# A change to a kernel

A Trainium2 kernel in Tile for eight cores. Each change is traced through the code before it is run; then its result is given, and at the end why.

## The inputs

From the reference program:

~~~python
D_MODEL = 2048
BATCH = 1
SEQ = 256
DEPTH = 1
MEM_LEN = 256
D_MIX = D_MODEL
POOL_WIDTH = D_MIX // 4
POOL_WINDOWS = (2, 4, 8, 16)
POOL_GROUPS = len(POOL_WINDOWS)
POOL_GROUP_DIM = POOL_WIDTH // POOL_GROUPS
MLA_V_DIM = 128
MLA_HEADS = (D_MIX // 2) // MLA_V_DIM
MLA_NOPE_DIM = 128
MLA_ROPE_DIM = 64
MLA_QK_DIM = MLA_NOPE_DIM + MLA_ROPE_DIM
Q_LORA_RANK = 512
KV_LORA_RANK = 256
X_HEADS = 4
X_WIDTH = D_MIX // 4
X_HEAD_DIM = X_WIDTH // X_HEADS
D_FF = 5632
CONV_WIDTH = 3
ROPE_THETA = 10000.0
NORM_EPS = 1e-6
Q_BLOCK = 128
IN_COLS = POOL_WIDTH + Q_LORA_RANK + KV_LORA_RANK + MLA_ROPE_DIM + X_WIDTH
IN_SPLITS = (
    POOL_WIDTH,
    POOL_WIDTH + Q_LORA_RANK,
    POOL_WIDTH + Q_LORA_RANK + KV_LORA_RANK,
    POOL_WIDTH + Q_LORA_RANK + KV_LORA_RANK + MLA_ROPE_DIM,
)
kernel_name = "hybrid_pool_mla_memxattn_convglu"
_drawn_inputs = setup_float32
def setup_float32(seed: int = 0) -> dict:
    key = jax.random.key(0)
    ks = jax.random.split(key, 24)
    f32 = jnp.float32
    L = DEPTH
    def nrm(k, shape, scale):
        return jax.random.normal(k, shape, f32) * scale
    def gain(k, n):
        return 1.0 + 0.02 * jax.random.normal(k, (L, n), f32)
    return {
        "x": nrm(ks[0], (BATCH, SEQ, D_MODEL), 1.0),
        "mem": nrm(ks[1], (BATCH, MEM_LEN, D_MODEL), 1.0),
        "g_mix": gain(ks[2], D_MODEL),
        "w_in": nrm(ks[3], (L, D_MODEL, IN_COLS), D_MODEL ** -0.5),
        "g_q_lat": gain(ks[4], Q_LORA_RANK),
        "w_q_up": nrm(ks[5], (L, Q_LORA_RANK, MLA_HEADS * MLA_QK_DIM), Q_LORA_RANK ** -0.5),
        "g_kv_lat": gain(ks[6], KV_LORA_RANK),
        "w_kv_up": nrm(ks[7], (L, KV_LORA_RANK, MLA_HEADS * (MLA_NOPE_DIM + MLA_V_DIM)), KV_LORA_RANK ** -0.5),
        "g_q_mla": gain(ks[8], MLA_QK_DIM),
        "g_k_mla": gain(ks[9], MLA_QK_DIM),
        "w_pool": nrm(ks[10], (L, POOL_GROUPS, POOL_GROUP_DIM, POOL_GROUP_DIM), POOL_GROUP_DIM ** -0.5),
        "pool_scale": 1.0 + 0.1 * jax.random.normal(ks[11], (L, POOL_WIDTH), f32),
        "g_mem": gain(ks[12], D_MODEL),
        "w_mem_kv": nrm(ks[13], (L, D_MODEL, 2 * X_WIDTH), D_MODEL ** -0.5),
        "g_q_x": gain(ks[14], X_HEAD_DIM),
        "g_k_x": gain(ks[15], X_HEAD_DIM),
        "w_o": nrm(ks[16], (L, D_MIX, D_MODEL), D_MIX ** -0.5),
        "g_ffn": gain(ks[17], D_MODEL),
        "w_gate": nrm(ks[18], (L, D_MODEL, D_FF), D_MODEL ** -0.5),
        "w_up": nrm(ks[19], (L, D_MODEL, D_FF), D_MODEL ** -0.5),
        "conv_w": nrm(ks[20], (L, CONV_WIDTH, D_FF), CONV_WIDTH ** -0.5),
        "conv_b": nrm(ks[21], (L, D_FF), 0.01),
        "w_down": nrm(ks[22], (L, D_FF, D_MODEL), D_FF ** -0.5),
    }
def setup_float32(seed=0):
    import zlib
    import numpy as np
    out = dict(_drawn_inputs(seed))
    spreads = {}
    factors = {'g_mix': 5.477,
     'g_q_lat': 8.0,
     'g_kv_lat': 8.0,
     'g_q_mla': 8.0,
     'g_k_mla': 8.0,
     'g_mem': 8.0,
     'g_q_x': 8.0,
     'g_k_x': 8.0,
     'g_ffn': 4.067,
     'conv_b': 26.708}
    for name, (base, spread) in spreads.items():
        noise = np.random.default_rng([zlib.crc32(name.encode()), seed]).standard_normal(out[name].shape)
        drawn = base * np.exp(spread * noise) if base else spread * noise
        out[name] = __import__('jax').numpy.asarray(drawn.astype(out[name].dtype))
    for name, factor in factors.items():
        out[name] = (out[name] * factor).astype(out[name].dtype)
    return out
def setup_inputs():
    return {k: jnp.asarray(v).astype(jnp.bfloat16) for k, v in setup_float32(0).items()}
~~~

## The kernel

This version passes the check below. Parts that the changes do not touch are left out, as marked.

~~~python
import contextlib
import math
import numpy as np
import ml_dtypes
import concourse.bass as bass
from concourse import mybir
ACT = mybir.ActivationFunctionType
ALU = mybir.AluOpType
AX = mybir.AxisListType
BF = mybir.dt.bfloat16
# ... lines 11 to 16 stand in the diff
    return {
        "w_in": (None, None, a),
        "w_q_up": (None, None, a),
        "w_kv_up": (None, None, a),
        "w_pool": (None, ("core_a", "core_b"), None, "hbm"),
        "pool_scale": (None, a),
        "w_mem_kv": (None, None, a),
        "w_o": (None, None, a),
        "g_ffn": (None, a),
        "w_gate": (None, None, a),
        "w_up": (None, None, a),
        "conv_w": (None, None, a),
        "conv_b": (None, a),
        "w_down": (None, None, a),
    }
def _constants():
    bf = ml_dtypes.bfloat16
    tok = np.arange(256)
    band = np.zeros((4, 256, 256), np.float64)
    for g, w in enumerate((2, 4, 8, 16)):
        for t in range(256):
            lo = max(0, t - w + 1)
            band[g, lo : t + 1, t] += 1.0 / min(t + 1, w)
            band[g, t, t] -= 1.0
# ... lines 41 to 48 left out
    ident = np.eye(128)
    q = np.arange(128)
    mask = np.where(q[None, :] <= q[:, None], 0.0, -1e30)
    cb = np.concatenate([ident, mask], 1)
    iskey = np.array([1.0, 1.0, 0.0, 0.0]).reshape(4, 1, 1) * np.ones((4, 128, 1))
    flag = np.concatenate([iskey, 1.0 - iskey], 2).astype(np.float32)
    band = band.reshape(4, 128, 512)
    return (
# ... lines 57 to 59 left out
        np.ascontiguousarray(cb).astype(bf),
        flag,
    )
def kernel(tc, ins, outs):
# ... lines 64 to 69 left out
    cb_d = nc.inline_tensor(cb_np, "cb_const")
    I = {k: (v[0] if k not in ("w_pool",) else v[0, 0]) for k, v in ins.items()}
    out = outs[0][0]
    with tc.sbuf_pool(name="w", bufs=1) as W, tc.psum_pool(name="ps", bufs=1) as PS:
        nsm = [0]
        early = contextlib.ExitStack()
        EP = early.enter_context(tc.sbuf_pool(name="early", bufs=1))
        def T(shape, dt, name):
            return W.tile(shape, dt, name=name)
        def col(name=None):
            nsm[0] += 1
            return W.tile([128, 1], F32, name=name or f"col{nsm[0]}")
        nc.scalar.preload_act_table_set("natural_log_exp_and_others")
        nhalf = W.tile([128, 4], F32, name="nhalf")
        nc.gpsimd.memset(nhalf[:], -0.5)
        consts = {}
        def const(v):
            if v not in consts:
                consts[v] = W.tile([128, 1], F32, name=f"const{len(consts)}")
                nc.gpsimd.memset(consts[v][:], v)
            return consts[v][:]
        def rsqrt(dst, src, scale, bias):
            nsm[0] += 1
            ln = W.tile([128, src.shape[-1]], F32, name=f"ln{nsm[0]}")
            nc.scalar.activation(
                ln[:], src, ACT.Ln, scale=scale, bias=const(bias) if isinstance(bias, float) else bias
            )
            nc.scalar.activation(dst, ln[:], ACT.Exp, scale=-0.5)
            return ln
        def pst(name, dt=F32):
            return PS.tile([128, 512 if dt == F32 else 1024], dt, tag="t", bufs=4, name=name)
        def psb(name):
            return PS.tile([128, 512], F32, tag="b", bufs=4, name=name)[:, 0:256]
        x_n = EP.tile([128, 2, 2048], BF, name="x_n")
        m_n = EP.tile([128, 2, 2048], BF, name="m_n")
        w_in = EP.tile([128, 16, 232], BF, name="w_in_s")
        cb = T([128, 256], BF, "cb")
        ident = cb[:, 0:128]
        maskb = cb[:, 128:256]
        idh = T([128, 128], F16, "idh")
        gm2 = T([128, 2, 16], BF, "gm2")
        z = T([128, 2, 8, 232], F16, "z")
        z_mine = T([128, 2, 232], F16, "z_mine")
        mkv = T([128, 8, 256], F16, "mkv")
        mkv_mine = T([128, 2, 128], F16, "mkv_mine")
        yA = T([128, 8, 256], BF, "yA")
        yA_mine = T([128, 256], BF, "yA_mine")
        yB = T([128, 8, 256], BF, "yB")
        yB_mine = T([128, 256], BF, "yB_mine")
        hT = [T([128, 8, 256], BF, f"hT{j}") for j in range(2)]
        h_mine = [T([128, 256], BF, f"h_mine{j}") for j in range(2)]
        st = T([128, 8, 2], F32, "st")
        st_mine = T([128, 2], F32, "st_mine")
        aT = [T([128, 8, 256], BF, f"aT{i}") for i in range(5)]
        a_mine = [T([128, 256], BF, f"a_mine{i}") for i in range(6)]
        aT5 = T([128, 4, 256], BF, "aT5")
        oT = hT
        o_mine = [T([128, 256], BF, f"o_mine{t}") for t in range(2)]
# ... lines 128 to 134 stand in the diff
                inc = cc.remote_dma_broadcast_einops(dst, src, remote_sem=s, repeat=repeat, sizes=sizes)
                cc.wait_inc(s, inc, acquire=[acquire])
            def gate(dma, after):
                tc.add_manual_dep(
                    dma.ins, after.ins.name,
                    mybir.DependencyInfo(mybir.DependencyClass.Sync, mybir.DependencyReason.DATA),
                    reason="keep the DMA queues free for the exchange",
                )
            ld = nc.sync.dma_start
# ... lines 144 to 151 stand in the diff
            ld(out=w_in[:, 8:16, :], in_=w_inv[:, 8:16, :])
            ld(out=gm2[:, 1, :], in_=I["g_mem"].rearrange("(p k) -> p k", k=16))
            w_mem = EP.tile([128, 16, 128], BF, name="w_mem")
            ld(out=w_mem[:], in_=I["w_mem_kv"].rearrange("(p k) c -> p k c", k=16))
            ld(out=m_n[:, 0, :], in_=I["mem"][0:128, :])
            gkl = T([128, 2], BF, "gkl")
            ld(out=gkl[:], in_=I["g_kv_lat"].rearrange("(p k) -> p k", k=2))
            wkv = T([128, 2, 256], BF, "wkv")
            ld(out=wkv[:], in_=I["w_kv_up"].rearrange("(p k) c -> p k c", k=2))
            ld(out=m_n[:, 1, :], in_=I["mem"][128:256, :])
            pid_sp = nc.sync.partition_id()
            h_sp = pid_sp // 2
            flag = T([128, 2], F32, "flag")
            ld(out=flag[:], in_=flag_d[bass.ds(h_sp, 1), :, :].rearrange("o p c -> (o p) c"))
            ld(out=stg[44:45, :], in_=ins["g_q_mla"][:, 0:128])
            ld(out=stg[45:46, :], in_=ins["g_k_mla"][:, 0:128])
            ld(out=stg[51:52, 0:64], in_=ins["g_q_mla"][:, 128:192])
            ld(out=stg[51:52, 64:96], in_=ins["g_q_mla"][:, 160:192])
            ld(out=stg[51:52, 96:128], in_=ins["g_q_mla"][:, 128:160])
            ld(out=stg[46:47, :], in_=ins["g_q_x"][:, :])
            ld(out=stg[47:48, :], in_=ins["g_k_x"][:, :])
            pid_pe = nc.tensor.partition_id()
            h_pe = pid_pe // 2
            v_pe = h_pe * 256 + 1024 + (pid_pe % 2) * 64
            onesb = T([128, 1], BF, "onesb")
            nc.gpsimd.memset(onesb[:], 1.0)
            onesf = T([128, 128], F32, "onesf")
            nc.gpsimd.memset(onesf[:], 1.0)
            warm = T([128, 128], BF, "warm")
            nc.vector.memset(warm[:], 0.0)
            pw = psb("pw")
            for n in range(24):
                nc.tensor.matmul(pw[:, 0:128], warm[:], warm[:], start=True, stop=True)
            def transposed(xn, t, nm, gain=None):
                xT = EP.tile([128, 16, 128], BF if gain is None else F16, tag="xT", bufs=2, name=f"{nm}T{t}")
                for half in range(2):
                    ps = pst(f"{nm}tp{t}{half}", BF)
                    for k in range(8):
                        nc.tensor.transpose(ps[:, k * 128 : k * 128 + 128], xn[:, t, half * 8 + k :: 16], ident)
                    hk = slice(half * 8, half * 8 + 8)
                    src = ps.rearrange("p (k t) -> p k t", k=8)
                    if gain is not None:
                        nc.vector.tensor_tensor(
                            xT[:, hk, :], src, gain[:, hk].unsqueeze(2).broadcast_to([128, 8, 128]), ALU.mult
                        )
                    elif half == 0:
                        nc.vector.tensor_copy(xT[:, hk, :], src)
# ... lines 199 to 204 stand in the diff
                ms = col()
                nc.scalar.activation(scr[:], x_n[:, t, :], ACT.Square, scale=16.0 / math.sqrt(2048.0), accum_out=ms[:])
                rs = col()
                rsqrt(rs[:], ms[:], 1.0, 256.0 * EPS)
                rss.append(rs)
# ... lines 210 to 223 stand in the diff
            ldz(wq[:], I["w_q_up"].rearrange("(p k) c -> p k c", k=4))
            gql = T([128, 4], BF, "gql")
            ldz(gql[:], I["g_q_lat"].rearrange("(p k) -> p k", k=4))
            nat = T([128, 2, 2, 64], F16, "nat")
            ldz(nat[:], nat_d[:, :, :, :])
            band = T([128, 512], F16, "band")
            ldz(band[:], band_d[bass.ds(h_sp, 1), :, :].rearrange("o p c -> (o p) c"))
            gkr = T([128, 64], BF, "gkr")
            ldz(gkr[:], ins["g_k_mla"][:, 128:192].broadcast_to([128, 64]))
            cst = T([128, 256], F16, "cst")
            ldz(cst[:], cst_d[:, :])
            ldz(stg[50:51, 0:64], ins["pool_scale"][:, :])
            wpool = T([128, 64], BF, "wpool")
            ldz(wpool[:], I["w_pool"])
            ldz(stg[48:50, :], I["g_ffn"].rearrange("(j p) -> j p", p=128))
            cw = I["conv_w"].rearrange("j c -> (j c)")
            ldz(stg[0:33, 0:64], cw.rearrange("(r c) -> r c", c=64))
            ldz(stg[0:32, 64:128], cw[64:2112].rearrange("(r c) -> r c", c=64))
            ldz(stg[33:44, 0:64], I["conv_b"].rearrange("(r c) -> r c", c=64))
# ... lines 243 to 285 stand in the diff
                for s, nm in ((0, "w_gate"), (1, "w_up")):
# ... lines 287 to 294 stand in the diff
            wqs = T([128, 4, 256], F16, "wqs")
            for k in range(4):
                nc.vector.tensor_scalar(wqs[:, k, 0:192], wq[:, k, :], gql[:, k : k + 1], None, ALU.mult)
            nc.gpsimd.tensor_scalar(wqs[:, :, 192:224], wqs[:, :, 160:192], -1.0, None, ALU.mult)
            nc.gpsimd.tensor_copy(wqs[:, :, 224:256], wqs[:, :, 128:160])
            cg = T([128, 2, 2, 64], F32, "cg")
            nc.gpsimd.tensor_tensor(cg[:], nat[:], gkr[:].unsqueeze(1).unsqueeze(1).broadcast_to([128, 2, 2, 64]), ALU.mult)
            stT = T([128, 52], F32, "stT")
            gqk = col("gqk")
            ggx = col("ggx")
            csg = T([128, 256], F32, "csg")
            def vectors():
                pstg = pst("pstg", BF)
                nc.tensor.transpose(pstg[:, 0:52], stg[0:52, :], cb[0:52, 0:52])
                nc.vector.tensor_copy(stT[:], pstg[:, 0:52])
                nc.vector.tensor_scalar(gqk[:], stT[:, 44:45], stT[:, 45:46], 0.0625, ALU.mult, ALU.mult)
                nc.vector.tensor_tensor(ggx[:], stT[:, 46:47], stT[:, 47:48], ALU.mult)
                nc.vector.tensor_scalar(csg[:], cst[:], stT[:, 51:52], 0.0625, ALU.mult, ALU.mult)
            zf = z.rearrange("p t r c -> p t (r c)")
            qT = T([128, 2, 256], F16, "qT")
            kT = T([128, 2, 256], F16, "kT")
            v_s = T([128, 2, 128], F16, "v_s")
            S192 = 1.0 / math.sqrt(192.0)
            D = [dict() for _ in range(2)]
            def scr2(name):
                return W.tile([128, 512], BF, tag="scr2", bufs=4, name=name)
            def mla_lat(t):
                d, zt = D[t], zf[:, t, :]
                ps = pst(f"ztp{t}", F16)
                for k in range(2):
                    nc.tensor.transpose(ps[:, k * 128 : k * 128 + 128], zt[:, 1024 + k : 1280 : 2], idh[:])
                for k in range(4):
                    nc.tensor.transpose(ps[:, 256 + k * 128 : 384 + k * 128], zt[:, 512 + k : 1024 : 4], idh[:])
                lat = T([128, 6, 128], F16, f"lat{t}")
                nc.vector.tensor_copy(lat[:, 0:2, :], ps[:, 0:256].rearrange("p (k t) -> p k t", k=2))
                msk = col()
                nc.scalar.activation(scr2(f"sk{t}")[:, 0:256], zt[:, 1024:1280], ACT.Square, scale=1.0 / 16.0, accum_out=msk[:])
                nc.vector.tensor_copy(lat[:, 2:6, :], ps[:, 256:768].rearrange("p (k t) -> p k t", k=4))
                msr = col()
                nc.scalar.activation(scr2(f"sr{t}")[:, 0:64], zt[:, 1280:1344], ACT.Square, scale=16.0 * S192, accum_out=msr[:])
                d["skv"], d["ask"], a, d["rea"] = col(), col(), col(), col()
                ln = rsqrt(d["skv"][:], msk[:], 1.0, EPS / 256.0)
                nc.scalar.activation(d["ask"][:], ln[:], ACT.Exp, scale=0.5)
                nc.vector.tensor_scalar(a[:], msk[:], EPS / 256.0, None, ALU.add)
                nc.vector.tensor_scalar(d["rea"][:], msr[:], EPS, a[:], ALU.add, ALU.mult)
                kr = zt[:, 1280:1344]
                ta = T([128, 64], F32, f"ta{t}")
                tb = T([128, 64], F32, f"tb{t}")
                nc.gpsimd.tensor_tensor(ta[:], kr, cg[:, t, 0, :], ALU.mult)
                nc.gpsimd.tensor_tensor(tb[:], kr, cg[:, t, 1, :], ALU.mult)
                kro = d["kro"] = T([128, 64], F32, f"kro{t}")
                nc.gpsimd.tensor_tensor(kro[:, 0:32], ta[:, 0:32], tb[:, 32:64], ALU.subtract)
                nc.gpsimd.tensor_tensor(kro[:, 32:64], ta[:, 32:64], tb[:, 0:32], ALU.add)
                d["lat"] = lat
            def mla_up(t):
                d, zt, lat = D[t], zf[:, t, :], D[t]["lat"]
                pkv = d["pkv"] = psb(f"pkv{t}")
                for k in range(2):
# ... lines 353 to 366 stand in the diff
                        nc.tensor.matmul(
                            pq[:, s * 128 : s * 128 + 128], wqs[:, k, s * 128 : s * 128 + 128], lat[:, 2 + k, :],
                            start=(k == 0), stop=(k == 3),
                        )
                sq = d["sq"] = scr2(f"sq{t}")
# ... lines 372 to 388 stand in the diff
                d["rq"] = col()
                rsqrt(d["rq"][:], pss[:, 0:1], 1.0 / 256.0, d["eq"][:])
            def softmax(d, psc, rq, nk, nm):
                mx = col()
# ... lines 393 to 405 stand in the diff
                psc = psb(f"psc{t}")
                nc.tensor.matmul(psc[:, 0:nk], qT[:, 0, tk], kT[:, 0, 0:nk], start=True, stop=False)
                nc.tensor.matmul(psc[:, 0:nk], qT[:, 1, tk], kT[:, 1, 0:nk], start=False, stop=False)
                nc.tensor.matmul(psc[:, tk], ident, maskb, start=False, stop=True)
                softmax(d, psc, d["rq"][:], nk, str(t))
# ... lines 411 to 426 stand in the diff
                        pd, zf[:, t, bass.ds(h_pe * 128, 128)], band[:, t * 256 : t * 256 + 256], start=(t == 0), stop=(t == 1)
# ... lines 428 to 433 stand in the diff
            mf = mkv.rearrange("p r c -> p (r c)")
            qx = T([128, 256], F16, "qx")
            rqx = T([128, 2], F32, "rqx")
            kx = T([128, 256], F16, "kx")
            pxT = T([128, 2, 256], F16, "pxT")
            M = [dict() for _ in range(2)]
            def mem_q():
                pqx = pst("pqx", F16)
                for t in range(2):
                    nc.tensor.transpose(
                        pqx[:, t * 128 : t * 128 + 128], zf[:, t, bass.ds(h_pe * 128 + 1344, 128)], idh[:]
                    )
                sqx = scr2("sqx")
                nc.scalar.activation(sqx[:, 0:256], pqx[:, 0:256], ACT.Square)
                nc.vector.tensor_scalar(qx[:], pqx[:, 0:256], ggx[:], None, ALU.mult)
                pqs = pst("pqs")
                for n in range(2):
                    nc.tensor.matmul(
                        pqs[:, n : n + 1], sqx[:, n * 128 : n * 128 + 128], onesb[:], start=True, stop=True
                    )
                rsqrt(rqx[:], pqs[:, 0:2], 1.0, 0.5 * EPS)
            def mem_k():
                pkx = pst("pkx", F16)
                for t in range(2):
                    nc.tensor.transpose(pkx[:, t * 128 : t * 128 + 128], mf[:, bass.ds(h_pe * 256 + t * 128, 128)], idh[:])
                nc.vector.tensor_copy(kx[:], pkx[:, 0:256])
            def mem_sc(t):
                psc = psb(f"pscx{t}")
# ... lines 462 to 472 stand in the diff
                for s in range(2):
# ... lines 474 to 502 stand in the diff
            wd = LP.tile([128, 5, 8, 256], BF, name="wd")
            wd5 = LP.tile([128, 4, 256], BF, name="wd5")
            x2 = [T([128, 256], F32, f"x2_{j}") for j in range(2)]
            pst_ = pst("pstat")
            sqs = []
            for j in range(2):
                cj = slice(j * 128, j * 128 + 128)
                po = psb(f"po{j}")
                for t in range(2):
                    nc.tensor.matmul(po[:, t * 128 : t * 128 + 128], xr[:, t, cj], ident, start=(t == 0), stop=False)
                for r in range(8):
                    nc.tensor.matmul(po[:], woB[:, r, cj], yB[:, r, :], start=False, stop=False)
                for r in range(8):
                    nc.tensor.matmul(po[:], woA[:, r, cj], yA[:, r, :], start=False, stop=(r == 7))
                evh = nc.vector.tensor_scalar(h_mine[j][:], po[:], stT[:, 48 + j : 49 + j], None, ALU.mult)
                send(hT[j][:], h_mine[j][:], hT[j][:])
                sq = T([128, 256], BF, f"sqo{j}")
                nc.scalar.activation(sq[:], po[:], ACT.Square)
                sqs.append(sq)
                nc.scalar.activation(x2[j][:], po[:], ACT.Copy)
            for t in range(2):
                for j in range(2):
                    nc.tensor.matmul(
                        pst_[:, t : t + 1], sqs[j][:, t * 128 : t * 128 + 128], onesb[:], start=(j == 0), stop=(j == 1)
# ... lines 527 to 533 stand in the diff
                ldm(wd[:, i], wdv[:, i * 128 : i * 128 + 128, :].rearrange("r p c -> p r c"), after=evh)
            for r in range(8):
                ldm(wd5[r * 16 : r * 16 + 16], wdv[r, 640:704, :].rearrange("(i p) c -> p i c", p=16), after=evh)
            ss = T([128, 2], F32, "ss")
            nc.vector.tensor_reduce(ss[:], st.rearrange("p r t -> p t r"), AX.X, ALU.add)
            mf_ = T([128, 2], F32, "mf_")
            nc.vector.tensor_scalar(mf_[:], ss[:], 1.0 / 2048.0, EPS, ALU.mult, ALU.add)
            rf = T([128, 2], F32, "rf")
            nc.gpsimd.tensor_tensor(rf[:], mf_[:], nhalf[:, 0:2], ALU.pow)
            prb = psb("prb")
            for t in range(2):
                dg = T([128, 128], F32, f"dg{t}")
                nc.vector.tensor_scalar(dg[:], idf[:], rf[:, t : t + 1], None, ALU.mult)
                nc.tensor.matmul(prb[:, t * 128 : t * 128 + 128], onesf[:], dg[:], start=True, stop=True)
            rb = T([128, 256], F32, "rb")
            nc.vector.tensor_copy(rb[:], prb[:])
            x2n = T([128, 2, 256], F32, "x2n")
            for t in range(2):
                pr = psb(f"pr{t}")
                for j in range(2):
# ... lines 554 to 561 stand in the diff
                if i < 5:
                    pg = psb(f"pg{i}")
                    pu = psb(f"pu{i}")
                    for s, p_ in ((0, pg), (1, pu)):
                        for n, (j, r) in enumerate(korder):
                            nc.tensor.matmul(
                                p_[:], wgu[:, 2 * r + j, s, i * 128 : i * 128 + 128], hT[j][:, r, :],
                                start=(n == 0), stop=(n == 15),
# ... lines 570 to 575 stand in the diff
                            pg[:], wl[:, 2 * r + j, :], hT[j][:, r, :], start=(n == 0), stop=(n == 15)
                        )
                    u5 = T([64, 256], F32, "u5")
                    nc.scalar.activation(u5[:], pg[64:128, :], ACT.Copy)
                    pu_ap = u5[:]
                gs = T([128, 258], BF, f"gs{i}")
                nc.gpsimd.memset(gs[:, 0:2], 0.0)
                w_c = [stT[0:np_, 11 * j + 2 * i : 11 * j + 2 * i + 1] for j in range(3)]
                b_c = stT[0:np_, 33 + 2 * i : 34 + 2 * i]
                nc.vector.tensor_tensor(gs[0:np_, 2:258], pg[0:np_, :], rb[0:np_, :], ALU.mult)
                c1 = LP.tile([128, 256], F32, tag="c1", bufs=2, name=f"c1_{i}")
                nc.vector.tensor_scalar(c1[0:np_], gs[0:np_, 2:258], w_c[2], b_c, ALU.mult, ALU.add)
                c2 = LP.tile([128, 256], F32, tag="c2", bufs=2, name=f"c2_{i}")
# ... lines 589 to 614 stand in the diff
~~~

## The check

Each version is built for the chip and then run in the instruction-level simulator with its race detector on. The run must end, and the outputs must be finite and agree with the reference within bounds. A version can fail by a data race, a semaphore race, a deadlock, NaN or inf, wrong values, a read of memory that it has not written, or a refusal by the build. The simulator fills memory that was never written with NaN and refuses most reads of bytes that still belong to an earlier tile. Tile gives a tile its slot at its first write; tiles of one tag take their slots in the order in which the code first writes them, while other ready work may be reordered; a deadlock over slots is found when the kernel is built.

## Change 1, to the kernel above

~~~diff
--- before.py
+++ after.py
@@ -11,6 +11,7 @@
 F32 = mybir.dt.float32
 F16 = mybir.dt.float16
 EPS = 1e-6
+ET = mybir.EngineType
 GROUPS = [list(range(8))]
 def input_shard_spec():
     a = ("core_a", "core_b", "hbm")
@@ -128,7 +129,9 @@
         shared = [z, mkv, yA, yB, *hT, st, *aT, aT5]
         with tc.collective(
             replica_groups=GROUPS, shared_outs=[s[:] for s in shared], sems=16
-        ) as cc:
+        ) as cc, tc.manual_schedule(
+            engines={ET.PE, ET.Activation, ET.DVE, ET.Pool, ET.SP}
+        ):
             sem_it = iter(cc.sems)
             def send(dst, src, acquire, repeat="R p f -> S p R f", sizes=None):
                 s = next(sem_it)
@@ -144,8 +147,8 @@
             stg = T([64, 128], BF, "stg")
             nc.gpsimd.memset(stg[:], 0.0)
             ld(out=x_n[:, 0, :], in_=I["x"][0:128, :])
-            nc.scalar.dma_start(out=cb[:], in_=cb_d[:, :])
-            nc.scalar.dma_start(out=gm2[:, 0, :], in_=I["g_mix"].rearrange("(p k) -> p k", k=16))
+            ld(out=cb[:], in_=cb_d[:, :])
+            ld(out=gm2[:, 0, :], in_=I["g_mix"].rearrange("(p k) -> p k", k=16))
             ld(out=x_n[:, 1, :], in_=I["x"][128:256, :])
             w_inv = I["w_in"].rearrange("(p k) c -> p k c", k=16)
             ld(out=w_in[:, 0:8, :], in_=w_inv[:, 0:8, :])
@@ -199,6 +202,9 @@
                     else:
                         nc.scalar.activation(xT[:, hk, :], src, ACT.Copy)
                 return xT
+            nc.vector.tensor_copy(idh[:], ident)
+            idf = T([128, 128], F32, "idf")
+            nc.vector.tensor_copy(idf[:], ident)
             xTs, rss = [], []
             for t in range(2):
                 scr = EP.tile([128, 2048], BF, tag="scr", bufs=1, name=f"xscr{t}")
@@ -210,14 +216,11 @@
                 xTs.append(transposed(x_n, t, "x", gm2[:, 0, :]))
             evz = []
             for t in range(2):
-                ps = pst(f"zps{t}")
+                ps = psb(f"zps{t}")
                 for k in range(16):
                     nc.tensor.matmul(ps[:, 0:232], xTs[t][:, k, :], w_in[:, k, :], start=(k == 0), stop=(k == 15))
                 evz.append(nc.scalar.activation(z_mine[:, t, :], ps[:, 0:232], ACT.Copy, scale=rss[t][:]))
                 send(z[:, t], z_mine[:, t, :], z[:, t])
-            nc.vector.tensor_copy(idh[:], ident)
-            idf = T([128, 128], F32, "idf")
-            nc.vector.tensor_copy(idf[:], ident)
             def ldz(out, in_):
                 gate(ld(out=out, in_=in_), evz[1])
             wq = T([128, 4, 192], BF, "wq")
@@ -243,43 +246,6 @@
             ldz(stg[33:43, 64:128], I["conv_b"][64:704].rearrange("(r c) -> r c", c=64))
             xr = T([128, 2, 256], BF, "xr")
             ldz(xr[:], I["x"][:, bass.ds(pid_sp * 256, 256)].rearrange("(t p) c -> p t c", p=128))
-            w_memg = EP.tile([128, 16, 128], F16, name="w_memg")
-            for k in range(0, 16, 4):
-                nc.vector.tensor_tensor(
-                    w_memg[:, k : k + 4, :], w_mem[:, k : k + 4, :],
-                    gm2[:, 1, k : k + 4].unsqueeze(2).broadcast_to([128, 4, 128]), ALU.mult,
-                )
-            evm = None
-            for t in range(2):
-                mT = transposed(m_n, t, "m")
-                ps = pst(f"mps{t}")
-                for k in range(16):
-                    nc.tensor.matmul(ps[:, 128:256], mT[:, k, :], mT[:, k, :], start=(k == 0), stop=(k == 15))
-                ms = col()
-                gscr = W.tile([128, 128], F32, name=f"gscr{t}")
-                nc.vector.scalar_tensor_tensor(
-                    gscr[:], ps[:, 128:256], 256.0 / 2048.0, idf[:], ALU.mult, ALU.mult, accum_out=ms[:]
-                )
-                for k in range(16):
-                    nc.tensor.matmul(ps[:, 0:128], mT[:, k, :], w_memg[:, k, :], start=(k == 0), stop=(k == 15))
-                rs = col()
-                rsqrt(rs[:], ms[:], 1.0, 256.0 * EPS)
-                sk = col()
-                kscr = W.tile([128, 128], BF, name=f"kscr{t}")
-                nc.scalar.activation(kscr[:], ps[:, 0:128], ACT.Square, scale=rs[:], accum_out=sk[:])
-                rk = col()
-                rsqrt(rk[:], sk[:], 1.0 / 128.0, EPS / 256.0)
-                fk = col()
-                nc.vector.tensor_scalar(fk[:], rk[:], flag[:, 0:1], flag[:, 1:2], ALU.mult, ALU.add)
-                evm = nc.vector.tensor_scalar(mkv_mine[:, t, :], ps[:, 0:128], rs[:], fk[:], ALU.mult, ALU.mult)
-            send(mkv[:], mkv_mine.rearrange("p t f -> p (t f)"), mkv[:])
-            def ldm(out, in_, after=None):
-                gate(ld(out=out, in_=in_), after or evm)
-            woA = T([128, 8, 256], BF, "woA")
-            woB = T([128, 8, 256], BF, "woB")
-            ldm(woB[:], I["w_o"][512:1536].rearrange("(r p) c -> p r c", p=128))
-            ldm(woA[0:64], I["w_o"][0:512].rearrange("(r p) c -> p r c", p=64))
-            ldm(woA[64:128], I["w_o"][1536:2048].rearrange("(r p) c -> p r c", p=64))
             wgu = T([128, 16, 2, 704], BF, "wgu")
             guc = []
             for c0, c1, kk in ((0, 256, 8), (256, 704, 4)):
@@ -287,8 +253,39 @@
                     src = I[nm].rearrange("(k p) c -> p k c", p=128)
                     for k in range(0, 16, kk):
                         guc.append((wgu[:, k : k + kk, s, c0:c1], src[:, k : k + kk, c0:c1]))
-            ldm(*guc[0])
-            early.close()
+            ldz(*guc[0])
+            w_memg = EP.tile([128, 16, 128], F16, name="w_memg")
+            for k in range(0, 16, 4):
+                nc.vector.tensor_tensor(
+                    w_memg[:, k : k + 4, :], w_mem[:, k : k + 4, :],
+                    gm2[:, 1, k : k + 4].unsqueeze(2).broadcast_to([128, 4, 128]), ALU.mult,
+                )
+            mTs, mps, mrs, mfk = [], [], [], []
+            def mem_gram(t):
+                ps = psb(f"mps{t}")
+                mps.append(ps)
+                for k in range(16):
+                    nc.tensor.matmul(ps[:, 128:256], mTs[t][:, k, :], mTs[t][:, k, :], start=(k == 0), stop=(k == 15))
+                ms = col()
+                gscr = W.tile([128, 128], F32, name=f"gscr{t}")
+                nc.vector.scalar_tensor_tensor(
+                    gscr[:], ps[:, 128:256], 256.0 / 2048.0, idf[:], ALU.mult, ALU.mult, accum_out=ms[:]
+                )
+                mrs.append((ms, col()))
+            def mem_up(t):
+                for k in range(16):
+                    nc.tensor.matmul(mps[t][:, 0:128], mTs[t][:, k, :], w_memg[:, k, :], start=(k == 0), stop=(k == 15))
+            def mem_norm(t):
+                ps, (ms, rs) = mps[t], mrs[t]
+                rsqrt(rs[:], ms[:], 1.0, 256.0 * EPS)
+                sk, rk, fk = col(), col(), col()
+                kscr = W.tile([128, 128], BF, name=f"kscr{t}")
+                nc.scalar.activation(kscr[:], ps[:, 0:128], ACT.Square, scale=rs[:], accum_out=sk[:])
+                rsqrt(rk[:], sk[:], 1.0 / 128.0, EPS / 256.0)
+                nc.vector.tensor_scalar(fk[:], rk[:], flag[:, 0:1], flag[:, 1:2], ALU.mult, ALU.add)
+                return nc.vector.tensor_scalar(mkv_mine[:, t, :], ps[:, 0:128], rs[:], fk[:], ALU.mult, ALU.mult)
+            mTs.append(transposed(m_n, 0, "m"))
+            mTs.append(transposed(m_n, 1, "m"))
             wkvs = T([128, 2, 256], F16, "wkvs")
             for k in range(2):
                 nc.vector.tensor_scalar(wkvs[:, k, :], wkv[:, k, :], gkl[:, k : k + 1], None, ALU.mult)
@@ -353,14 +350,10 @@
                     nc.tensor.matmul(pkv, lat[:, k, :], wkvs[:, k, :], start=(k == 0), stop=(k == 1))
                 n2 = col()
                 nc.scalar.activation(scr2(f"sn{t}")[:, 0:128], pkv[:, 0:128], ACT.Square, scale=S192, accum_out=n2[:])
-                rkn = col()
-                rsqrt(rkn[:], n2[:], 1.0, d["rea"][:])
-                kn = d["kn"] = T([128, 256], F16, f"kn{t}")
-                nc.vector.tensor_scalar(kn[:, 0:128], pkv[:, 0:128], rkn[:], None, ALU.mult)
-                nc.vector.tensor_scalar(
-                    kn[:, 128:256].rearrange("p (a b) -> p a b", a=2),
-                    d["kro"][:].unsqueeze(1).broadcast_to([128, 2, 64]), rkn[:], d["ask"][:], ALU.mult, ALU.mult,
-                )
+                d["rkn"] = col()
+                rsqrt(d["rkn"][:], n2[:], 1.0, d["rea"][:])
+            def mla_q(t):
+                d, zt, lat = D[t], zf[:, t, :], D[t]["lat"]
                 pq = d["pq"] = psb(f"pq{t}")
                 for s in range(2):
                     for k in range(4):
@@ -372,17 +365,27 @@
                 nc.scalar.activation(sq[:, 0:256], pq, ACT.Square)
                 msq = col()
                 nc.scalar.activation(scr2(f"sql{t}")[:], zt[:, 512:1024], ACT.Square, scale=1.0 / math.sqrt(512.0), accum_out=msq[:])
-                nc.scalar.activation(v_s[:, t, :], pkv[:, 128:256], ACT.Copy, scale=d["skv"][:])
                 d["eq"] = col()
                 nc.vector.tensor_scalar(d["eq"][:], msq[:], EPS / 256.0, 192.0 / 256.0 * EPS, ALU.add, ALU.mult)
+            def mla_k(t):
+                d, tk = D[t], slice(t * 128, t * 128 + 128)
+                rkn = d["rkn"]
+                kn = T([128, 256], F16, f"kn{t}")
+                nc.vector.tensor_scalar(kn[:, 0:128], d["pkv"][:, 0:128], rkn[:], None, ALU.mult)
+                nc.vector.tensor_scalar(
+                    kn[:, 128:256].rearrange("p (a b) -> p a b", a=2),
+                    d["kro"][:].unsqueeze(1).broadcast_to([128, 2, 64]), rkn[:], d["ask"][:], ALU.mult, ALU.mult,
+                )
+                pk = pst(f"pk{t}", F16)
+                for s in range(2):
+                    nc.tensor.transpose(pk[:, s * 128 : s * 128 + 128], kn[:, s * 128 : s * 128 + 128], idh[:])
+                d["pk"] = pk
+                nc.scalar.activation(v_s[:, t, :], d["pkv"][:, 128:256], ACT.Copy, scale=d["skv"][:])
             def mla_qk(t):
                 d, tk = D[t], slice(t * 128, t * 128 + 128)
+                nc.vector.tensor_copy(kT[:, :, tk], d["pk"][:, 0:256].rearrange("p (s t) -> p s t", s=2))
                 nc.vector.tensor_scalar(qT[:, 0, tk], d["pq"][:, 0:128], gqk[:], None, ALU.mult)
                 nc.vector.tensor_tensor(qT[:, 1, tk], d["pq"][:, 128:256], csg[:, tk], ALU.mult)
-                pk = pst(f"pk{t}", F16)
-                for s in range(2):
-                    nc.tensor.transpose(pk[:, s * 128 : s * 128 + 128], d["kn"][:, s * 128 : s * 128 + 128], idh[:])
-                nc.vector.tensor_copy(kT[:, :, tk], pk[:, 0:256].rearrange("p (s t) -> p s t", s=2))
                 pss = pst(f"pss{t}")
                 nc.tensor.matmul(pss[:, 0:1], d["sq"][:, 0:128], onesb[:], start=True, stop=False)
                 nc.tensor.matmul(pss[:, 0:1], d["sq"][0:64, 128:256], onesb[0:64], start=False, stop=True)
@@ -393,13 +396,17 @@
                 nc.vector.reduce_max(mx[:], psc[:, 0:nk], AX.X)
                 nb = col()
                 nc.vector.tensor_scalar(nb[:], mx[:], rq, -1.0, ALU.mult, ALU.mult)
-                pe = T([128, 256], F16, f"pe{nm}")
-                sm = col()
-                nc.scalar.activation(pe[:, 0:nk], psc[:, 0:nk], ACT.Exp, bias=nb[:], scale=rq, accum_out=sm[:])
+                d["pe"] = T([128, 256], F16, f"pe{nm}")
+                d["sm"] = col()
+                nc.scalar.activation(d["pe"][:, 0:nk], psc[:, 0:nk], ACT.Exp, bias=nb[:], scale=rq, accum_out=d["sm"][:])
+            def probs(d, nk, nm):
                 rc = col()
-                nc.vector.reciprocal(rc[:], sm[:])
-                pn = d["pn"] = T([128, 256], F16, f"pn{nm}")
-                nc.vector.tensor_scalar(pn[:, 0:nk], pe[:, 0:nk], rc[:], None, ALU.mult)
+                nc.vector.reciprocal(rc[:], d["sm"][:])
+                pn = T([128, 256], F16, f"pn{nm}")
+                nc.vector.tensor_scalar(pn[:, 0:nk], d["pe"][:, 0:nk], rc[:], None, ALU.mult)
+                pp = d["pp"] = pst(f"pp{nm}", F16)
+                for s in range(nk // 128):
+                    nc.tensor.transpose(pp[:, s * 128 : s * 128 + 128], pn[:, s * 128 : s * 128 + 128], idh[:])
             def mla_sc(t):
                 d, tk = D[t], slice(t * 128, t * 128 + 128)
                 nk = (t + 1) * 128
@@ -411,16 +418,13 @@
             def mla_pv(t):
                 d, tk = D[t], slice(t * 128, t * 128 + 128)
                 nk = (t + 1) * 128
-                pp = pst(f"pp{t}", F16)
-                for s in range(t + 1):
-                    nc.tensor.transpose(pp[:, s * 128 : s * 128 + 128], d["pn"][:, s * 128 : s * 128 + 128], idh[:])
                 pT = T([128, 2, 128], F16, f"pT{t}")
-                nc.vector.tensor_copy(pT[:, 0 : t + 1, :], pp[:, 0:nk].rearrange("p (s t) -> p s t", t=128))
+                nc.vector.tensor_copy(pT[:, 0 : t + 1, :], d["pp"][:, 0:nk].rearrange("p (s t) -> p s t", t=128))
                 py = psb(f"py{t}")
                 for s in range(t + 1):
                     nc.tensor.matmul(py[:, 0:128], v_s[:, s, :], pT[:, s, :], start=(s == 0), stop=(s == t))
                 return nc.scalar.activation(yB_mine[:, tk], py[:, 0:128], ACT.Copy)
-            def pool():
+            def pool_a():
                 pd = psb("pd")
                 for t in range(2):
                     nc.tensor.matmul(
@@ -428,6 +432,8 @@
                     )
                 dT = T([128, 256], BF, "dT")
                 nc.scalar.activation(dT[:], pd, ACT.Copy)
+                return dT
+            def pool_b(dT):
                 pyp = psb("pyp")
                 nc.tensor.matmul(pyp[0:64, :], wpool[:], dT[:], start=True, stop=True)
                 nc.vector.tensor_scalar(yA_mine[0:64, :], pyp[0:64, :], stT[0:64, 50:51], 16.0, ALU.mult, ALU.mult)
@@ -462,11 +468,8 @@
                 nc.tensor.matmul(psc, qx[:, t * 128 : t * 128 + 128], kx[:], start=True, stop=True)
                 softmax(M[t], psc, rqx[:, t : t + 1], 256, f"x{t}")
             def mem_p(t):
-                pp = pst(f"ppx{t}", F16)
-                for s in range(2):
-                    nc.tensor.transpose(pp[:, s * 128 : s * 128 + 128], M[t]["pn"][:, s * 128 : s * 128 + 128], idh[:])
                 nc.vector.tensor_copy(
-                    pxT[:, :, t * 128 : t * 128 + 128], pp[:, 0:256].rearrange("p (s t) -> p s t", s=2)
+                    pxT[:, :, t * 128 : t * 128 + 128], M[t]["pp"][:, 0:256].rearrange("p (s t) -> p s t", s=2)
                 )
             def mem_v():
                 pym = psb("pym")
@@ -474,29 +477,53 @@
                     nc.tensor.matmul(pym[0:64, :], mf[:, bass.ds(v_pe + s * 128, 64)], pxT[:, s, :], start=(s == 0), stop=(s == 1))
                 return nc.scalar.activation(yA_mine[64:128, :], pym[0:64, :], ACT.Copy, scale=16.0)
             mla_lat(0)
+            mem_gram(0)
+            mla_up(0)
+            mem_up(0)
             mla_lat(1)
+            mem_gram(1)
+            mla_q(0)
+            mla_up(1)
+            mem_norm(0)
+            mla_k(0)
+            mem_up(1)
+            mla_q(1)
             vectors()
-            mla_up(0)
-            mla_up(1)
+            mla_k(1)
+            evm = mem_norm(1)
+            send(mkv[:], mkv_mine.rearrange("p t f -> p (t f)"), mkv[:])
+            early.close()
             mla_qk(0)
             mla_sc(0)
             mla_qk(1)
             mla_sc(1)
             mem_q()
+            probs(D[0], 128, "0")
+            dT = pool_a()
             mla_pv(0)
-            pool()
+            probs(D[1], 256, "1")
+            pool_b(dT)
+            mem_k()
             evb = mla_pv(1)
             send(yB[:], yB_mine[:], yB[:])
-            mem_k()
             mem_sc(0)
             mem_sc(1)
+            probs(M[0], 256, "x0")
             mem_p(0)
+            probs(M[1], 256, "x1")
             mem_p(1)
             eva = mem_v()
             send(yA[:], yA_mine[:], yA[:])
-            with tc.issue_after(eva.ins):
-                nc.scalar.preload_act_table_set("silu_and_others")
-            for g in guc[1:3]:
+            nc.scalar.preload_act_table_set("silu_and_others")
+            def ldm(out, in_, after=None):
+                gate(ld(out=out, in_=in_), after or evm)
+            woA = T([128, 8, 256], BF, "woA")
+            woB = T([128, 8, 256], BF, "woB")
+            ldm(woB[:], I["w_o"][512:1536].rearrange("(r p) c -> p r c", p=128))
+            ldm(woA[0:64], I["w_o"][0:512].rearrange("(r p) c -> p r c", p=64))
+            ldm(woA[64:128], I["w_o"][1536:2048].rearrange("(r p) c -> p r c", p=64))
+            ldm(*guc[1])
+            for g in guc[2:4]:
                 ldm(*g, after=eva)
             late = contextlib.ExitStack()
             LP = late.enter_context(tc.sbuf_pool(name="late", bufs=1, reuse_waits="tile"))
@@ -527,7 +554,7 @@
                     )
             nc.vector.tensor_copy(st_mine[:], pst_[:, 0:2])
             send(st[:], st_mine[:], st[:])
-            for g in guc[3:]:
+            for g in guc[4:]:
                 ldm(*g, after=evh)
             wdv = I["w_down"].rearrange("(r f) c -> r f c", r=8)
             for i in range(5):
@@ -554,8 +581,6 @@
                     nc.tensor.transpose(pr[:, j * 128 : j * 128 + 128], x2[j][:, t * 128 : t * 128 + 128], idf[:])
                 nc.vector.tensor_copy(x2n[:, t, :], pr[:])
             wl = LP.tile([128, 16, 128], BF, name="wl")
-            for s in range(2):
-                nc.vector.tensor_copy(wl[:, :, s * 64 : s * 64 + 64], wgu[:, :, s, 640:704])
             korder = [(j, r) for j in range(2) for r in range(8)]
             for i in range(6):
                 np_ = 128 if i < 5 else 64
@@ -570,6 +595,8 @@
                             )
                     pu_ap = pu[:]
                 else:
+                    for s in range(2):
+                        nc.vector.tensor_copy(wl[:, :, s * 64 : s * 64 + 64], wgu[:, :, s, 640:704])
                     pg = psb(f"pg{i}")
                     for n, (j, r) in enumerate(korder):
                         nc.tensor.matmul(
@@ -589,26 +616,27 @@
                 nc.vector.scalar_tensor_tensor(c2[0:np_], gs[0:np_, 1:257], w_c[1], c1[0:np_], ALU.mult, ALU.add)
                 c3 = LP.tile([128, 256], F32, tag="c3", bufs=2, name=f"c3_{i}")
                 nc.vector.scalar_tensor_tensor(c3[0:np_], gs[0:np_, 0:256], w_c[0], c2[0:np_], ALU.mult, ALU.add)
-                sl = LP.tile([128, 256], F32, tag="sl", bufs=2, name=f"sl{i}")
+                sl = LP.tile([128, 256], BF, tag="sl", bufs=2, name=f"sl{i}")
                 nc.scalar.activation(sl[0:np_], c3[0:np_], ACT.Silu)
-                sr = LP.tile([128, 256], F32, tag="sr", bufs=2, name=f"sr{i}")
-                nc.gpsimd.tensor_tensor(sr[0:np_], sl[0:np_], rb[0:np_, :], ALU.mult)
-                nc.vector.tensor_tensor(a_mine[i][0:np_, :], pu_ap, sr[0:np_], ALU.mult)
+                sr = LP.tile([128, 256], BF, tag="sr", bufs=2, name=f"sr{i}")
+                nc.vector.tensor_tensor(sr[0:np_], pu_ap, rb[0:np_, :], ALU.mult)
+                nc.vector.tensor_tensor(a_mine[i][0:np_, :], sl[0:np_], sr[0:np_], ALU.mult)
                 if i < 5:
                     send(aT[i][:], a_mine[i][:], aT[i][:])
                 else:
                     send(aT5[:], a_mine[i][0:64, :], aT5[:], "R (i p) f -> S (R p) i f", {"i": 4})
+            pdn = [psb(f"pdn{t}") for t in range(2)]
+            for i in range(5):
+                for t in range(2):
+                    for r in range(8):
+                        nc.tensor.matmul(
+                            pdn[t], aT[i][:, r, t * 128 : t * 128 + 128], wd[:, i, r, :], start=(i == 0 and r == 0), stop=False
+                        )
             for t in range(2):
                 tk = slice(t * 128, t * 128 + 128)
-                po = psb(f"pdn{t}")
-                n = 0
-                for i in range(5):
-                    for r in range(8):
-                        nc.tensor.matmul(po[:], aT[i][:, r, tk], wd[:, i, r, :], start=(n == 0), stop=False)
-                        n += 1
                 for i in range(4):
-                    nc.tensor.matmul(po[:], aT5[:, i, tk], wd5[:, i, :], start=False, stop=(i == 3))
-                nc.vector.tensor_tensor(o_mine[t][:], po[:], x2n[:, t, :], ALU.add)
+                    nc.tensor.matmul(pdn[t], aT5[:, i, tk], wd5[:, i, :], start=False, stop=(i == 3))
+                nc.vector.tensor_tensor(o_mine[t][:], pdn[t], x2n[:, t, :], ALU.add)
                 send(oT[t][:], o_mine[t][:], oT[t][:])
                 nc.sync.dma_start(out=out[tk, :], in_=oT[t].rearrange("p r c -> p (r c)"))
             late.close()
~~~

### Trace

1. Hunks in order.
 - `ET` is added, and the collective's `with` gains `tc.manual_schedule` over PE, Activation, DVE, Pool and SP.
 - `cb` and `gm2[:, 0, :]` move from the scalar queue to `ld` (sync).
 - `idh` and `idf` are written before the x loop.
 - `zps{t}` moves from tag "t" to tag "b".
 - The mem block is split into `mem_gram`, `mem_up` and `mem_norm`. `mps{t}` moves to tag "b". `guc[0]` is gated on `evz[1]`. `woA`/`woB` loads move later.
 - `mla_up` is split into `mla_up`, `mla_q` and `mla_k`, with `d["rkn"]` and `d["pk"]` handed on.
 - `softmax` is split, and `probs` holds `d["pp"]` (tag "t").
 - `pool` is split into `pool_a` and `pool_b`.
 - The call order is rewritten; `early.close()` moves after the mkv send.
 - The `guc` slices shift by one.
 - The `wl` copies move into i == 5.
 - `sl` and `sr` become BF, and `sr`'s product moves to DVE.
 - Both `pdn` tiles are open together in the down projection.

2. New names and moved reads. `idh` is now written from `ident` after `cb`'s load is issued and before any use. `ld` is defined above the `cb` load. `idf` is written before `mem_gram` reads it. `flag` is loaded before `mem_norm`. `d["kro"]` and `d["ask"]` come from `mla_lat(t)`, which precedes `mla_k(t)`. `gqk` and `csg` come from `vectors()`, ahead of `mla_qk(0)`. `stT` is written there too, ahead of `pool_b`. Every new name has a writer ahead of its reader in code.

3. `guc`: first `guc[0]` under `ldz`, then `guc[1]` under `ldm`, `guc[2:4]` and `guc[4:]`. The list has 2·2 entries for c0=0 and 2·4 for c0=256, so 12 in all, and 0, 1, 2–3, 4–11 covers each once.

4. `xT` (tag "xT", bufs=2): xT0 and xT1 are last read by the z matmuls, then mT0 and mT1 take the two slots and are read through `mem_up(1)`. Four first writes, never more than two live. `early.close()` follows `mem_norm(1)`, after the last read of `mTs` and `w_memg`.

5. The tag "scr2" (4 slots): sk0, sr0, sn0, sk1, sr1, sq0, sql0, sn1, sq1, sql1, sqx. Only sq0 and sq1 outlive their producing phase, being read in `mla_qk`; sqx is read within `mem_q`, and the others need no later reader. Two spare slots remain.

6. PSUM tag "b" has four slots by `PS.tile([128, 512], F32, tag="b", bufs=4, name=name)`, one bank each. Is there always a free slot when the next tile is first written? First writes in code order are pw, zps0, zps1, mps0, pkv0, mps1, pq0, pkv1, pq1.
 - pw takes slot 0 and ends with the 24 warm matmuls.
 - zps0 takes slot 1 and zps1 slot 2; each ends at its `evz` activation.
 - mps0 (`mem_gram(0)`) takes slot 3.
 - pkv0 (`mla_up(0)`) takes slot 0.
 - mps1 (`mem_gram(1)`) takes slot 1.
 - pq0 (`mla_q(0)`) takes slot 2.
 - pkv1 (`mla_up(1)`) needs a fifth.

7. Which of the four may be released by then? The calls read `mem_gram(1)`, `mla_q(0)`, `mla_up(1)`, `mem_norm(0)`, `mla_k(0)`.
 - mps0 is still read by `nc.scalar.activation(kscr[:], ps[:, 0:128], ACT.Square` and by the `mkv_mine` product, both in `mem_norm(0)`, after `mla_up(1)`.
 - pkv0 is still read by `d["pkv"][:, 0:128]` and `d["pkv"][:, 128:256]` in `mla_k(0)`, later again.
 - mps1 awaits `mem_up(1)` and `mem_norm(1)`.
 - pq0 awaits `mla_qk(0)`.
 All four have unissued readers.

8. Could a reader run ahead of pkv1 and free its slot? The cheapest is `mem_norm(0)`, whose inputs are ready after `mem_up(0)`. Its ACT instructions stand in code behind `mla_up(1)`'s `nc.scalar.activation(scr2(f"sn{t}")[:, 0:128], pkv[:, 0:128], ACT.Square` and its `rsqrt`. A scheduler free to reorder could hoist them, but `tc.manual_schedule` names Activation, DVE and PE, so each keeps the written order. The Trainium skill's page on PSUM describes the ScalarE queue as strict FIFO, so ACT itself will not pass the blocked Square either.

9. The cycle closes. PE's first pkv1 matmul waits for a slot. The earliest slot is mps0's, which needs `mem_norm(0)` on ACT. ACT has the pkv1 Square ahead of it, and that Square waits for PE's pkv1 matmul. mps0's other reader, the DVE product, needs `rs[:]` and `fk[:]`, which come from those same ACT instructions. pkv0 is no way out: `mla_k(0)`'s ACT copy is behind the same Square, and its `pk` transposes follow pkv1 on PE. pq0 and mps1 are later still.

10. Is the count sensitive to the move of `zps` to tag "b"? zps0 and zps1 are released by `evz`, well before pq0, so they do not enter it. The four holders are mps0, mps1, pkv0 and pq0, whatever happened earlier. The old code kept `mps` in tag "t", outside this count.

11. The rest of "b", supposing pkv1 got a slot: pq1 comes after `mem_norm(0)` and `mla_k(0)` have freed two, leaving mps1, pq0, pkv1 and pq1, exactly four. psc0 follows `mem_norm(1)`, `mla_k(1)` and `mla_qk(0)`, which free mps1, pkv1 and pq0. pdn0 and pdn1 are two tiles at the end. Only the pkv1 write exceeds four.

12. Tag "t" (4 slots) has, among others, ztp0, ztp1, pk0, pstg, pk1, pss0, with pk0 and pk1 held until their `mla_qk`; pp0, pp1, ppx0 and ppx1 are each held briefly. At most three are live, so no cycle shows there.

13. The tail: `sr` on DVE reads one PSUM operand (`pu_ap`, or `u5` in SBUF for i = 5) and `rb` from SBUF, legal as at most one PSUM tensor input. The second product reads only SBUF. Each `pdn` has its own bank, with one `start` at i == 0, r == 0 and a stop at the last aT5 matmul, so interleaving does not clear the other's bits. The `wl` copy at i == 5 precedes its matmuls.

14. Weighing: the one fault found is the fifth live tile of tag "b" at `mla_up(1)`, with its releases queued behind its own consumer on ACT. It does not depend on timing, and a deadlock over slots is found when the kernel is built. The forecast is a deadlock, met before any simulated value matters.

Verdict before the run: it deadlocks (chance of passing: 5 in 100).

### Result

The version deadlocked.

~~~text
concourse.bass_interp.DeadlockException: Deadlock detected!
Tile pkv1_553 (needed by I-554, InstMatmult from kernel.py::350) is waiting for a slot of tag 'b' of pool 'ps' (bufs=4); all of that tag's slots are held by mps0_436, mps1_516, pkv0_457, pq0_537.
If the tiles on a line above must be live at the same time, raise bufs= for their tag or give some of them another tag.
Core 0, ins I-555, InstMatmult from kernel.py::350 deadlocked waiting for instruction I-554, InstMatmult from kernel.py::350 to start in instruction I-555
Core 0, ins I-558, InstActivation from kernel.py::352 deadlocked waiting for instruction I-555, InstMatmult from kernel.py::350 to complete in instruction I-558
Core 0, ins I-561, InstActivation from kernel.py::95 deadlocked waiting for instruction I-558, InstActivation from kernel.py::352 to complete in instruction I-561
Core 0, ins I-562, InstActivation from kernel.py::98 deadlocked waiting for instruction I-561, InstActivation from kernel.py::95 to complete in instruction I-562
Core 0, ins I-564, InstActivation from kernel.py::95 deadlocked waiting for instruction I-562, InstActivation from kernel.py::98 to start in instruction I-564
Core 0, ins I-565, InstActivation from kernel.py::98 deadlocked waiting for instruction I-564, InstActivation from kernel.py::95 to complete in instruction I-565
Core 0, ins I-570, InstActivation from kernel.py::283 deadlocked waiting for instruction I-565, InstActivation from kernel.py::98 to complete in instruction I-570
Core 0, ins I-572, InstActivation from kernel.py::95 deadlocked waiting for instruction I-570, InstActivation from kernel.py::283 to complete in instruction I-572
Core 0, ins I-574, InstTensorScalarPtr from kernel.py::285 deadlocked waiting for instruction I-573,
~~~

## Trying a fix

Steps 6 to 9 found it: pkv1_553 needs a fifth slot of tag 'b' (bufs=4) behind mps0_436, mps1_516, pkv0_457 and pq0_537; I-558 is the blocking Square. A repair must release mps0 first; issuing `mem_norm(0)` before `mla_up(1)` does so without another bank.

~~~diff
--- before.py
+++ after.py
@@ -484,6 +484,6 @@
             mem_gram(1)
             mla_q(0)
+            mem_norm(0)
             mla_up(1)
-            mem_norm(0)
             mla_k(0)
             mem_up(1)
~~~

All inputs of `mem_norm(0)` now precede pkv1 in every written engine order, so mps0 is released and pkv1 can take its slot. `mla_k(0)` then releases pkv0 before pq1. Tag 'b' peaks at four, with no spare slot, and no bank or SBUF is added. The remaining risk is a later fault hidden by the deadlock, in the left-out lines or in the moved loads and sends. A pass is likely. Chance of passing: 85 in 100.

The patched version passed the check.

The run confirms that the swap ends the deadlock and that no second fault shows in the simulator; the patched version was not run on a chip. The patch cures the fault for the check. It gives up an overlap of the change: the pkv1 matmuls now wait for all of `mem_norm(0)`, whose place behind `mla_up(1)` is lost. The moves of `mps` and `zps` to tag "b" stay. The try's "A repair must release mps0 first" is too strong. By the printed code, moving `mla_k(0)` in front of `mla_up(1)` would release pkv0 for pkv1 instead, and `mem_norm(0)` would still release mps0 before pq1; that order was not run.

## Why change 1 failed

A tile waits for its first write until a slot of its tag is free. The message shows this, and the call list shows which readers stand too late to free one.

Before the change the `mps` tiles stood in tag "t", so tag "b" held only the two `pkv` and two `pq` tiles through `mla_up(0)` and `mla_up(1)`, four tiles for its four slots.

On a chip. The build stops while the instructions are being ordered, so no program exists and nothing reaches a chip.

The trace in hindsight. The forecast before the first run was right. Steps 6 to 9 decided it.

Step 9 is loose in one clause: "`rs[:]` and `fk[:]`, which come from those same ACT instructions". `rs` does, but `fk` is written by `nc.vector.tensor_scalar(fk[:], rk[:], ...)`, on DVE from ACT's `rk`. The cycle is unchanged.

Step 8 inferred from the name `tc.manual_schedule` that engines keep the written order; the message's chain bears it out. Steps 11 to 13 closed doubts that the failing build never reached. The patched version has those lines as written, and its pass shows for the simulator that they hold no fault.

To carry over. When a change under a manual schedule moves tiles into a tag or reorders the calls that use it, list that tag's first writes in call order against each tile's last reader, and check whether a reader that would free a slot is queued behind the consumer of the tile waiting for it.
